# A change to a kernel

A Trainium2 kernel in Tile. Each change is traced through the code before it is run; then its result is given, and at the end why.

## The inputs

From the reference program:

~~~python
D_MODEL = 1024
BATCH = 1
SEQ = 1024
DEPTH = 2
N_MIXERS = 2
N_A_LAYERS = (DEPTH + 1) // 2
N_B_LAYERS = DEPTH // 2
NORM_EPS = 1e-5
D_FF = 4 * D_MODEL
N_MOD = 6
S5_WIDTH = D_MODEL
S5_GROUP = 16
S5_GROUPS = S5_WIDTH // S5_GROUP
S5_STATE = 64
S5_CHUNK = 128
S5_DT_MIN = 0.001
S5_DT_MAX = 0.1
M2_D_INNER = 2 * D_MODEL
M2_HEADDIM = 64
M2_HEADS = M2_D_INNER // M2_HEADDIM
M2_GROUPS = 4
M2_HPG = M2_HEADS // M2_GROUPS
M2_STATE = 128
M2_CONV = 4
M2_CHUNK = 128
M2_CONV_DIM = M2_D_INNER + 2 * M2_GROUPS * M2_STATE
M2_IN_DIM = M2_D_INNER + M2_CONV_DIM + M2_HEADS
M2_DT_MIN = 0.001
M2_DT_MAX = 0.1
kernel_name = 'hybrid_s5_ssd_adaln_trunk'
~~~

The reference program's inputs, by name, type and shape:

~~~text
x: float32 [1, 1024, 1024]
c: float32 [1, 1024]
ada_w: float32 [2, 1024, 6144]
ada_b: float32 [2, 6144]
norm_mix_g: float32 [2, 1024]
norm_mlp_g: float32 [2, 1024]
mlp_w1: float32 [2, 1024, 4096]
mlp_w2: float32 [2, 4096, 1024]
s5_w_in: float32 [1, 1024, 1024]
s5_lambda_re: float32 [1, 64, 64]
s5_lambda_im: float32 [1, 64, 64]
s5_log_dt: float32 [1, 64]
s5_b_re: float32 [1, 64, 64, 16]
s5_b_im: float32 [1, 64, 64, 16]
s5_c_re: float32 [1, 64, 16, 64]
s5_c_im: float32 [1, 64, 16, 64]
s5_d: float32 [1, 1024]
s5_w_glu: float32 [1, 1024, 2048]
s5_b_glu: float32 [1, 2048]
m2_w_in: float32 [1, 1024, 5152]
m2_conv_w: float32 [1, 4, 3072]
m2_conv_b: float32 [1, 3072]
m2_dt_bias: float32 [1, 32]
m2_a_log: float32 [1, 32]
m2_d: float32 [1, 32]
m2_norm_g: float32 [1, 2048]
m2_w_out: float32 [1, 2048, 1024]
final_norm_g: float32 [1024]
~~~

## The kernel

This version passes the check below. Parts that the changes do not touch are left out, as marked.

~~~python
import math
import struct
from contextlib import ExitStack
from types import SimpleNamespace
import concourse.bass as bass
import concourse.tile as tile
from concourse import mybir
from concourse.masks import make_identity
from concourse._compat import with_exitstack
F32 = mybir.dt.float32
F32R = mybir.dt.float32r
I32 = mybir.dt.int32
AF = mybir.ActivationFunctionType
ALU = mybir.AluOpType
PSUM = bass.MemoryType.PSUM
DRAM = bass.MemoryType.DRAM
P = 128
D = 1024
L = 1024
HT = 512
KT = D // P
EARLY = 5
DOWN = "b11", "t3", "t2", "b22", "t1", "t4", "b21"
UPS = 14
EPS = 1e-5
MAGIC = 12582912.0
TWO_PI = 6.283185
C_ADAB = 0
C_GMIX = 96
C_GMLP = 112
C_GFIN = 128
C_BGLU = 136
C_CONVW = 152
C_CONVB = 248
C_D = 272
C_NG = 288
C_N = 304
def bits(v):
    return struct.unpack("I", struct.pack("f", v))[0]
def unbits(v):
    return struct.unpack("f", struct.pack("I", v))[0]
def half_of(half):
    return slice(half * HT, half * HT + HT)
def blk(i, n=P):
    return slice(i * n, i * n + n)
def psum(K):
    K.turn += 1
    i = K.turn % (6 if K.wide else 4)
    if i >= 4:
        return K.pw.tile([P, 512], F32, tag="pw", name="pd")
    return (K.ps if i < 2 or not K.psb else K.psb).tile([P, 512], F32, tag="ps", name="pd")
def psw(K):
    return K.pw.tile([P, 512], F32, tag="pw", name="pm")
def tmp(K, name):
    return K.tmp.tile([P, 512], F32, tag="t", bufs=6, name=name)
def split(K, hi, lo, src):
    K.nc.scalar.copy(hi, src)
    K.nc.vector.tensor_tensor(lo, src, hi.bitcast(F32), op=ALU.subtract)
def unit(K, src, n=1024):
    return unit_of(K, unit_raw(K, src, n), n)
def unit_raw(K, src, n=1024):
    raw = K.raw.tile([P, 1024], F32, tag="raw", name="raw")[:, 0:n]
    K.nc.sync.dma_start(raw, src)
    return raw
def unit_of(K, raw, n=1024):
    K.wturn = (K.wturn + 1) % len(K.wring)
    wt = K.wring[K.wturn]
    hi = wt.tile([P, 1024], F32R, tag="whi", name="whi")[:, 0:n]
    lo = wt.tile([P, 1024], F32R, tag="wlo", name="wlo")[:, 0:n]
    split(K, hi, lo, raw)
    return hi, lo
def unit_ring(K, *pools):
    K.wring, K.wturn = list(pools), -1
def mm3(K, ps, terms, start=True, stop=True, more=False):
    n = len(terms)
    for i, (wh, wl, xh, xl) in enumerate(terms):
        K.nc.tensor.matmul(ps, wh, xh, start=start and i == 0, stop=False, skip_group_check=more)
        K.nc.tensor.matmul(ps, wh, xl, start=False, stop=False, skip_group_check=more)
        K.nc.tensor.matmul(ps, wl, xh, start=False, stop=stop and i == n - 1, skip_group_check=more)
def project(K, u, h, half, p=None, ks=range(KT)):
    p = p or psum(K)
    wh, wl = u
    terms = [(wh[:, blk(k)], wl[:, blk(k)], *h[k][half]) for k in ks]
    mm3(K, p, terms, ks[0] == 0, ks[-1] == KT - 1)
    return p
def rsqrt(K, y, v):
    V = K.nc.vector
    n = v.shape[1]
    i = K.tmp.tile([P, n], I32, tag="rsi", name="rsi")
    t = K.tmp.tile([P, n], F32, tag="rst", name="rst")
    V.tensor_scalar(i, v.bitcast(I32), 1, None, op0=ALU.logical_shift_right)
# ... lines 92 to 95 left out
        V.tensor_tensor(t, t, v, op=ALU.mult)
        V.scalar_tensor_tensor(y, t, 1.5, yy, op0=ALU.add, op1=ALU.mult)
        yy = y
def pss(K):
    return K.pss.tile([P, 512], F32, tag="pss", name="pn")
def spread(K, y, bank=pss):
    pb = bank(K)
    for j in range(4):
        K.nc.tensor.matmul(pb[:, blk(j)], y[:, j:j + 1].to_broadcast([P, P]), K.ident, start=True, stop=True)
    return pb
def rstd_half(K, xs, bank=pss, between=lambda: None):
    nc = K.nc
    ss = tmp(K, "ss")
    for k, xa in enumerate(xs):
        if k == 0:
            nc.scalar.activation(ss, xa, AF.Square)
        else:
            sq = tmp(K, "sq")
            nc.scalar.activation(sq, xa, AF.Square)
            nc.vector.tensor_tensor(ss, ss, sq, op=ALU.add)
    pt = pss(K)
    for j in range(4):
        nc.tensor.matmul(pt[:, j:j + 1], ss[:, blk(j)], K.ones, start=True, stop=True)
    v = K.tmp.tile([P, 4], F32, tag="rsv", name="rsv")
    nc.vector.tensor_scalar(v, pt[:, 0:4], 1.0 / D, EPS, op0=ALU.mult, op1=ALU.add)
    y = K.tmp.tile([P, 4], F32, tag="rsy", name="rsy")
    rsqrt(K, y, v)
    between()
    return spread(K, y, bank)
def rstd_first(K, x):
    nc = K.nc
    pr = [psw(K), psw(K)]
    for k in range(KT):
        for f in range(2):
            sq = tmp(K, "sq")
            nc.scalar.activation(sq, x[k][f], AF.Square)
            nc.tensor.matmul(pr[f][0:1], K.ones, sq, start=k == 0, stop=k == KT - 1)
    pt = columns(K, pr, 8)
    v = K.tmp.tile([P, 8], F32, tag="rfv", name="rfv")
    nc.vector.tensor_scalar(v, pt[:, 0:8], 1.0 / D, EPS, op0=ALU.mult, op1=ALU.add)
    y = K.tmp.tile([P, 8], F32, tag="rfy", name="rfy")
    rsqrt(K, y, v)
    return [spread(K, y[:, f * 4:f * 4 + 4], psw) for f in range(2)]
def norm_steps(K, x, half, each, bank, order):
    nc = K.nc
    ss = K.br.tile([P, HT], F32, tag="ss", name="ss", bufs=1)
    for n, k in enumerate(order):
        if n == 0:
            nc.scalar.activation(ss, x[k][half], AF.Square)
        else:
            sq = tmp(K, "sq")
            nc.scalar.activation(sq, x[k][half], AF.Square)
            nc.vector.tensor_tensor(ss, ss, sq, op=ALU.add)
        yield
    yield
    pt = bank(K)
    for j in range(4):
        nc.tensor.matmul(pt[:, j:j + 1], ss[:, blk(j)], K.ones, start=True, stop=True)
    v = K.tmp.tile([P, 4], F32, tag="rsv", name="rsv")
    nc.vector.tensor_scalar(v, pt[:, 0:4], 1.0 / D, EPS, op0=ALU.mult, op1=ALU.add)
    y = K.tmp.tile([P, 4], F32, tag="rsy", name="rsy")
    rsqrt(K, y, v)
    for _ in range(4):
        yield
    pb = spread(K, y, bank)
    yield
    for k in order:
        each(k, pb)
        yield
def norm_tile(K, x, h, pb, G, sh):
    t = tmp(K, "nt")
    K.nc.vector.scalar_tensor_tensor(t, x, G, pb, op0=ALU.mult, op1=ALU.mult)
    shift_split(K, t, h, sh)
def shift_split(K, t, h, sh):
    hi, lo = h
    K.nc.scalar.activation(hi, t, AF.Identity, bias=sh)
    K.nc.vector.scalar_tensor_tensor(lo, t, sh, hi.bitcast(F32), op0=ALU.add, op1=ALU.subtract)
def h_tile(K, k, half, s, dtype=F32R):
    nm = f"h{k}{half}{'hl'[s]}"
    return K.hp.tile([P, HT], dtype, tag=nm, name=nm)
def h_half(K, h, half):
    for k in range(KT):
        h[k][half] = (h_tile(K, k, half, 0), h_tile(K, k, half, 1))
def h_new():
    return [[None, None] for _ in range(KT)]
def x_tiles(pool, order=range(KT)):
    x = h_new()
    for k in order:
        for f in range(2):
            x[k][f] = pool.tile([P, HT], F32, tag=f"x{k}{f}", name=f"x{k}{f}")
    return x
def x_load(K, x, src, ks=range(KT)):
    for k in ks:
        for f in range(2):
            K.nc.sync.dma_start(x[k][f], src[k, :, half_of(f)])
def together(main, other, ratio):
    for _ in main:
        for _ in range(ratio):
            next(other, None)
def drain(gen):
    for _ in gen:
        pass
def mod_rows(K, pool, c):
    nc = K.nc
    t = K.raw.tile([P, 1024], F32, tag="raw", name="craw")
    nc.sync.dma_start(t, c.to_broadcast([P, D]))
    K.cond = pool.tile([P, D], F32, name="cond")
    nc.scalar.activation(K.cond, t, AF.Tanh, scale=0.5)
    nc.vector.scalar_tensor_tensor(K.cond, K.cond, 1.0, t, op0=ALU.add, op1=ALU.mult)
def mod_setup(K):
    nc = K.nc
    cc, tc = K.tmp.tile([P, 8], F32, tag="cc", name="cc"), K.tmp.tile([P, 8], F32, tag="ct", name="ct")
    nc.scalar.dma_start(cc, K.io.ccol)
    nc.scalar.activation(tc, cc, AF.Tanh, scale=0.5)
    K.condc = K.const.tile([P, 8], F32, name="condc")
    nc.vector.scalar_tensor_tensor(K.condc, tc, 1.0, cc, op0=ALU.add, op1=ALU.mult)
    K.mod = K.const.tile([P, 96], F32, name="mod")
    K.G = K.const.tile([P, 32], F32, name="G")
def mod_block(K, ada, i, j):
    nc = K.nc
    o = i * 48 + j * 8
    acc = K.tmp.tile([P, 8], F32, tag="macc", name="macc")
    for k in range(8):
        mod_dot(K, ada[i, j * 8 + k], acc[:, k:k + 1])
        if k < 7:
            yield
    m = K.mod[:, o:o + 8]
    nc.vector.scalar_tensor_tensor(
        m, acc, 0.5, K.cst[:, C_ADAB + o:C_ADAB + o + 8], op0=ALU.mult, op1=ALU.add
    )
    if j in (1, 4):
        s = i * 2 + (j == 4)
        g0 = (C_GMLP if j == 4 else C_GMIX) + i * 8
        nc.vector.scalar_tensor_tensor(
            K.G[:, s * 8:s * 8 + 8], m, 1.0, K.cst[:, g0:g0 + 8], op0=ALU.add, op1=ALU.mult
        )
    yield
def mod_dot(K, w, acc):
    pool, bufs = (K.adap, K.nada) if K.adap else (K.raw, 4)
    r = pool.tile([P, 1024], F32, tag="ada" if K.adap else "raw", name="ada", bufs=bufs)
    K.nc.sync.dma_start(r, w)
    K.nc.vector.scalar_tensor_tensor(r, r, 1.0, K.cond, op0=ALU.mult, op1=ALU.mult, accum_out=acc)
def columns(K, rows, n):
    nc = K.nc
    row = K.wt.tile([P, 1024], F32, tag="whi", name="row")
    for f, r in enumerate(rows):
        nc.scalar.copy(row[0:1, half_of(f)], r[0:1])
    pt = pss(K)
    for j in range(n):
        nc.tensor.matmul(pt[:, j:j + 1], row[0:1, blk(j)], K.ones[0:1], start=True, stop=True)
    return pt
def mod_first(K):
    nc, V, io = K.nc, K.nc.vector, K.io
    def tile():
        return K.adap.tile([P, 1024], F32, tag="ada", name="ada", bufs=K.nada)
    blocks, rows = [], []
    for j in range(4):
        t = tile().rearrange("p (k c) -> p k c", k=2)
        nc.sync.dma_start(t, io.ada0[2 * j:2 * j + 2, :, 0:HT].rearrange("k p c -> p k c"))
        blocks.append(t)
    for i in list(range(4, 16)):
        t = tile()
        nc.sync.dma_start(t, io.ada[0, i])
        rows.append((i, t))
    pr = psum(K)
    for k in range(KT):
        nc.tensor.matmul(
            pr[0:1], K.condc[:, k:k + 1], blocks[k // 2][:, k % 2], start=k == 0, stop=k == KT - 1
        )
    pt = columns(K, [pr], 4)
    acc = K.tmp.tile([P, 16], F32, tag="mac0", name="mac0", bufs=1)
    for i, r in rows:
        V.scalar_tensor_tensor(r, r, 1.0, K.cond, op0=ALU.mult, op1=ALU.mult, accum_out=acc[:, i:i + 1])
    for n, (src, a, b) in enumerate(((pt, 0, 4), (acc, 4, 8), (acc, 8, 16))):
        V.scalar_tensor_tensor(
            K.mod[:, a:b], src[:, a:b], 0.5, K.cst[:, C_ADAB + a:C_ADAB + b], op0=ALU.mult, op1=ALU.add
        )
    V.scalar_tensor_tensor(
        K.G[:, 0:8], K.mod[:, 8:16], 1.0, K.cst[:, C_GMIX:C_GMIX + 8], op0=ALU.add, op1=ALU.mult
    )
def mod_gate(K, ada, k):
    V = K.nc.vector
    acc = K.tmp.tile([P, 1], F32, tag="mac1", name="mac1")
    mod_dot(K, ada[0, 16 + k], acc)
    m = K.mod[:, 16 + k:17 + k]
    V.scalar_tensor_tensor(m, acc, 0.5, K.cst[:, C_ADAB + 16 + k:C_ADAB + 17 + k], op0=ALU.mult, op1=ALU.add)
    V.tensor_scalar(K.g1h[:, k:k + 1], m, 0.5, None, op0=ALU.mult)
def mods(K, ada, i, js):
    for j in js:
        yield from mod_block(K, ada, i, j)
def modv(K, i, j):
    return K.mod[:, i * 48 + j * 8:i * 48 + j * 8 + 8]
def up_save(K, x, half, save):
    for k in range(KT):
        K.nc.gpsimd.dma_start(save[k, :, half_of(half)], x[k][half])
def up_first(K, x, G, sh, save):
    nc, V = K.nc, K.nc.vector
    h = h_new()
    h_half(K, h, 0)
    up_save(K, x, 0, save)
    pb = rstd_half(K, [x[k][0] for k in range(KT)])
    for k in range(KT):
        t, (hi, lo) = x[k][0], h[k][0]
        V.scalar_tensor_tensor(t, t, G[:, k:k + 1], pb, op0=ALU.mult, op1=ALU.mult)
        nc.scalar.activation(hi, t, AF.Identity, bias=sh[:, k:k + 1])
        V.scalar_tensor_tensor(lo, t, sh[:, k:k + 1], hi.bitcast(F32), op0=ALU.add, op1=ALU.subtract)
    return SimpleNamespace(b11=[h[k][0] for k in range(4)], b21=[h[4 + k][0] for k in range(4)])
def up_second(K, pan, pool, x, G, sh, save):
    nc, V = K.nc, K.nc.vector
    def panel(nm):
        return [
            tuple(pool.tile([P, HT], F32R, tag=f"{nm}{j}{s}", name=f"{nm}{j}{s}") for s in "hl") for j in range(4)
        ]
    pan.b22 = [(h_tile(K, 4 + j, 1, 0), h_tile(K, 4 + j, 1, 1)) for j in range(4)]
    pan.t1 = [(h_tile(K, j, 1, 0), h_tile(K, j, 1, 1)) for j in range(4)]
    pan.t4, pan.t3, pan.t2 = panel("t4"), panel("t3"), panel("t2")
    up_save(K, x, 1, save)
    dsh = K.tmp.tile([P, 4], F32, tag="dsh", name="dsh")
    V.tensor_tensor(dsh, sh[:, 4:8], sh[:, 0:4], op=ALU.subtract)
    pb = rstd_half(K, [x[k][1] for k in range(KT)])
    for _ in range(4):
        yield
    for j in range(4):
        t11, t12, t21, t22 = x[j][0], x[j][1], x[4 + j][0], x[4 + j][1]
        for k in (j, 4 + j):
            V.scalar_tensor_tensor(x[k][1], x[k][1], G[:, k:k + 1], pb, op0=ALU.mult, op1=ALU.mult)
        V.tensor_tensor(t11, t12, t11, op=ALU.subtract)
        t2 = tmp(K, "t2")
# ... lines 324 to 343 left out
def of_pair(m):
    i = m // 2 * 4 + m % 2
    return i, i + 2
class Up:
    def __init__(self, K, w1, bscr, sscr, cscr):
        self.K, self.w1, self.bscr, self.sscr, self.cscr = K, w1, bscr, sscr, cscr
    def bank(self, m):
        K = self.K
        return (K.ps if m % 4 < 2 else K.psb).tile([P, 512], F32, tag="ps", name="px")
    def second_bank(self):
        return self.K.pw.tile([P, 512], F32, tag="pw", name="pv")
    def product(self, p, u, o, panel, start):
        w = [a[:, o:o + HT] for a in u]
        mm3(self.K, p, [(w[0][:, blk(j)], w[1][:, blk(j)], *panel[j]) for j in range(4)], start, more=True)
    def held(self, p, name, to=None):
        t = tmp(self.K, name)
        if to is None:
            self.K.nc.scalar.copy(t, p)
        else:
            self.K.nc.vector.tensor_tensor(t, to, p, op=ALU.add)
        return t
    def act(self, t, p=None, on_act=False):
        nc = self.K.nc
        if p is not None:
            nc.vector.tensor_tensor(t, t, p, op=ALU.add)
        if on_act:
            nc.scalar.activation(t, t, AF.Relu)
            nc.scalar.activation(t, t, AF.Square)
        else:
            nc.vector.scalar_tensor_tensor(t, t, 0.0, t, op0=ALU.max, op1=ALU.mult)
        return t
    def put(self, nm, m, t):
        self.K.nc.gpsimd.dma_start(self.bscr[DOWN.index(nm)][m // 2][m % 2], t)
    def minus(self, nm, m, a, b, to=None):
        t = to if to is not None else self.K.to.tile([P, HT], F32, tag="tt", name="tt", bufs=4)
        self.K.nc.vector.tensor_tensor(t, a, b, op=ALU.subtract)
        self.put(nm, m, t)
        return t
    def early(self, m, pan):
        nc = self.K.nc
        u0 = unit(self.K, self.w1[of_pair(m)[0]])
        X, Z = self.bank(m), self.second_bank()
        self.product(X, u0, 0, pan.b11, True)
        s1 = self.held(X, "s1")
        nc.gpsimd.dma_start(self.sscr[m], s1)
        self.product(Z, u0, HT, pan.b21, True)
        nc.gpsimd.dma_start(self.cscr[m], self.act(self.held(Z, "s1z", s1), None, True))
    def sums(self, m, pool, late):
        K, V, g = self.K, self.K.nc.vector, SimpleNamespace(m=m)
        r0, r1 = g.raws = [unit_raw(K, self.w1[i]) for i in of_pair(m)]
        g.u0 = unit_of(K, r0) if late else None
        a22 = pool.tile([P, 1024], F32R, tag="br", name="a22", bufs=2)
        g.a22 = a22[:, 0:HT], a22[:, HT:]
        split(K, *g.a22, r1[:, HT:])
        V.tensor_tensor(r1[:, HT:], r1[:, 0:HT], r1[:, HT:], op=ALU.add)
        V.tensor_tensor(r1[:, 0:HT], r0[:, 0:HT], r1[:, 0:HT], op=ALU.subtract)
        V.tensor_tensor(r0[:, 0:HT], r1[:, HT:], r0[:, 0:HT], op=ALU.subtract)
        V.tensor_tensor(r0[:, HT:], r0[:, HT:], r0[:, 0:HT], op=ALU.subtract)
        return g
    def units(self, g):
        g.u1 = unit_of(self.K, g.raws[0])
        g.u2 = unit_of(self.K, g.raws[1])
    def begin(self, g, pan):
        K, m = self.K, g.m
# ... lines 408 to 423 left out
    def middle(self, g, pan):
        K, m = self.K, g.m
        if not g.u0:
            g.b12 = self.K.to.tile([P, HT], F32, tag="b12", name="b12", bufs=2)
            K.nc.sync.dma_start(g.b12, self.cscr[m])
        self.product(g.X, g.u2, HT, pan.t1, False)
        g.b21 = self.act(g.s7, g.X, not g.u0)
        self.put("b21", m, g.b21)
        self.product(g.W, g.a22, 0, pan.t4, False)
        g.b22 = self.act(g.s2, g.W, not g.u0)
        self.put("b22", m, g.b22)
        self.minus("t3", m, g.b22, g.b12)
    def last(self, g, pan):
        self.product(g.X, g.u1, HT, pan.b22, False)
    def finish(self, g):
        K, m = self.K, g.m
        if g.s is None:
            b11 = K.to.tile([P, HT], F32, tag="b12", name="r", bufs=2)
            K.nc.scalar.activation(b11, g.X, AF.Relu)
            self.act(b11)
        else:
            b11 = self.act(g.s, g.X, True)
        self.put("b11", m, b11)
        t1 = self.minus("t1", m, g.b12, b11, g.b12)
        t2 = self.minus("t2", m, g.b22, t1)
        self.minus("t4", m, g.b21, t2)
def mlp_down(K, pool, x, bscr, w2, gate, xscr, mid, extra):
    nc, V = K.nc, K.nc.vector
    held = [h_tile(K, p % 8, 0, p // 8, F32) for p in range(16)]
    A11, A12, A21, A22 = range(4)
    def block(s, a, i):
        return w2[s, i, :, a * 256:a * 256 + 256].rearrange("i p c -> p i c")
    def raw_w(q, s, after):
# ... lines 457 to 464 left out
        for a in ((A21,), (A22,), (A12,), (A21, A22), (A22,), (A12,))[q - 1]:
            t = K.raw.tile([P, 1024], F32, tag="raw", name="raw")
# ... lines 467 to 471 left out
    def raw_b(q, s):
        if q == 0:
            t = K.raw.tile([P, 1024], F32, tag="raw", name="br")
        else:
            t = (K.wz, pool)[s // 2 % 2].tile([P, 1024], F32, tag="br", name="br", bufs=2)
        t = t.rearrange("p (a t) -> p a t", a=2)
        nc.sync.dma_start(t, bscr[q][s].rearrange("a p t -> p a t"))
        return t
    def split_w(q, s, raw):
        wt = K.wring[(K.wturn + 1) % len(K.wring)]
# ... lines 482 to 486 left out
        K.wturn = (K.wturn + 1) % len(K.wring)
        hi = wt.tile([P, 1024], F32R, tag="whi", name="whi")
        lo = wt.tile([P, 1024], F32R, tag="wlo", name="wlo")
# ... lines 490 to 497 left out
    def split_w3(s, raw):
        for j in range(2):
            c = half_of(j)
            V.tensor_tensor(raw[:, c], raw[:, c], held[2 * s + j], op=ALU.subtract)
    def split_b(s, t):
        b = []
        for j in range(2):
            k = (2 * s + j) % 8
            b.append((h_tile(K, k, 1, 0), h_tile(K, k, 1, 1)))
            split(K, *b[j], t[:, j])
        return b
    steps = [(q, s) for q in range(7) for s in range(8)]
    raws, ready = {}, {}
    def load(n, after=None):
        if n < len(steps):
            raws[n] = raw_w(*steps[n], after), raw_b(*steps[n])
    def prepare(n):
        if n < len(steps):
            q, s = steps[n]
            w, b = raws.pop(n)
            if q == 3:
                split_w3(s, w[0])
            ready[n] = split_w(q, s, w), split_b(s, b)
    def evacuate(q, i, p):
        def add(m, f):
            V.scalar_tensor_tensor(x[m][f], p, gate[:, m:m + 1], x[m][f], op0=ALU.mult, op1=ALU.add)
        a, b = 2 * i, 2 * i + 1
        for m, f in (
            ((a, 1),), ((b, 0), (b, 1)), ((b, 1),), ((a, 0),), ((b, 0), (a, 0)), ((b, 1),), ((a, 1),)
        )[q]:
            add(m, f)
    def banks(q):
        if q in (0, 6):
            return [(K.ps if i < 2 else K.psb).tile([P, HT], F32, tag="ps", name="py") for i in range(4)]
        if q in (1, 3, 5):
            return [psw(K) if i < 3 else pss(K) for i in range(4)]
# ... lines 534 to 538 left out
    X = None
    back = [(k, 1) for k in range(0, KT, 2)] + [(k, f) for k in range(1, KT, 2) for f in range(2)]
    back += [(k, 0) for k in range(0, KT, 2)]
    for n, (q, s) in enumerate(steps):
# ... lines 543 to 552 left out
        if s == 0:
            X = X if q == 4 or q == 2 else banks(q)
            if q == 0:
                first = X
            if q in (2, 4):
                X = first
# ... lines 559 to 568 left out
        if q == 4 and s == 7:
            norms = mid(0, lambda K: K.ps.tile([P, 512], F32, tag="ps", name="pn"), range(KT))
# ... lines 571 to 593 left out
def accumulate(K, us, a, f, m, x, gate, to=None):
    p = psum(K)
    wh, wl = us[m // 2]
    o = (m % 2) * 4
    mm3(K, p, [(wh[:, blk(o + k)], wl[:, blk(o + k)], *a[f, k]) for k in range(4)])
    o = (to or x)[m][f]
    K.nc.vector.scalar_tensor_tensor(o, p, gate[:, m:m + 1], x[m][f], op0=ALU.mult, op1=ALU.add)
def exp_acc(K, pool, x, n, minus_one=False):
    V = K.nc.vector
    def T(nm, dt=F32):
        return pool.tile([P, n], dt, tag=f"ea_{nm}{n}", bufs=1, name=f"ea_{nm}")
# ... lines 605 to 607 left out
    V.tensor_scalar(k, xc, 1.4426950408889634, MAGIC, op0=ALU.mult, op1=ALU.add)
    V.tensor_scalar(k, k, MAGIC, None, op0=ALU.subtract)
# ... lines 610 to 612 left out
    V.tensor_scalar(p, r, fact[8], None, op0=ALU.mult)
    for i in range(7, 0, -1):
        V.scalar_tensor_tensor(p, p, fact[i], r, op0=ALU.add, op1=ALU.mult)
    V.tensor_scalar(k, k, 127.0, None, op0=ALU.add)
    V.tensor_copy(ki, k)
    V.tensor_scalar(ki, ki, 23, None, op0=ALU.logical_shift_left)
    s = ki.bitcast(F32)
    V.tensor_tensor(p, p, s, op=ALU.mult)
    V.tensor_tensor(e, p, s, op=ALU.add)
# ... lines 622 to 626 left out
def sines(K, out, t, turn, bias, u):
    V = K.nc.vector
    V.tensor_scalar(u, t, turn, MAGIC, op0=ALU.add, op1=ALU.add)
    V.scalar_tensor_tensor(u, u, MAGIC, t, op0=ALU.subtract, op1=ALU.subtract)
    K.nc.scalar.activation(out, u, AF.Sin, bias=bias, scale=-TWO_PI)
def s5_tables(K, keep, pool, Lm):
    nc, V, S = K.nc, K.nc.vector, SimpleNamespace()
    def T(nm, n=64):
        return pool.tile([P, n], F32, name=nm, tag=nm, bufs=1)
    def KT_(nm, n=64):
        return keep.tile([P, n], F32, name=nm, tag=nm, bufs=1)
# ... lines 638 to 643 left out
        V.tensor_scalar(b, t, TWO_PI, None, op0=ALU.mult)
        o[nm] = (t, b)
    S.sgn, S.nsgn, S.quarter = KT_("sgn", 1), KT_("nsgn", 1), KT_("quarter", 1)
# ... lines 647 to 652 left out
    V.tensor_tensor(a, re, dt, op=ALU.mult)
    V.tensor_tensor(th, im, dt, op=ALU.mult)
# ... lines 655 to 657 left out
    V.tensor_scalar(k, k, MAGIC, None, op0=ALU.subtract)
# ... lines 659 to 665 left out
    mag = pool.tile([P, 64, 9], F32, name="mag", tag="mag", bufs=1)
# ... lines 667 to 672 left out
    S.rho = KT_("rho")
    V.tensor_copy(S.rho, mag[:, :, 8])
    it = pool.tile([P, 132], I32, name="iti", tag="iti", bufs=1)
    nc.gpsimd.iota(it, pattern=[[1, 132]], base=0, channel_multiplier=0)
    S.iota = KT_("iota", 132)
    V.tensor_copy(S.iota, it)
    ph = pool.tile([P, 64, 9], F32, name="ph", tag="ph", bufs=1)
# ... lines 680 to 685 left out
    S.R = []
    for nm in "12":
        r = keep.tile([P, 64, 9], F32, name="R" + nm, tag="R" + nm, bufs=1)
        u = pool.tile([P, 64, 9], F32, name="su", tag="su", bufs=1)
        sines(K, r, ph, *o[nm], u)
        V.tensor_tensor(r, r, mag, op=ALU.mult)
        S.R.append(r)
    S.phi, kk = KT_("phi"), T("phik")
    V.tensor_scalar(kk, rt, 8.0, MAGIC, op0=ALU.mult, op1=ALU.add)
    V.tensor_scalar(kk, kk, MAGIC, None, op0=ALU.subtract)
    V.scalar_tensor_tensor(S.phi, rt, 8.0, kk, op0=ALU.mult, op1=ALU.subtract)
    s2, nr, ni = T("s2"), T("nr"), T("ni")
    nc.scalar.activation(s2, rt, AF.Sin, scale=TWO_PI / 2)
    nc.scalar.activation(ni, rt, AF.Sin, scale=TWO_PI)
    V.tensor_tensor(s2, s2, s2, op=ALU.mult)
    V.tensor_tensor(s2, s2, m1, op=ALU.mult)
    V.scalar_tensor_tensor(nr, s2, -2.0, em1, op0=ALU.mult, op1=ALU.add)
    V.tensor_tensor(ni, ni, m1, op=ALU.mult)
    den, t = T("den"), T("dent")
    V.tensor_tensor(den, re, re, op=ALU.mult)
    V.tensor_tensor(t, im, im, op=ALU.mult)
    V.tensor_tensor(den, den, t, op=ALU.add)
    V.reciprocal(den, den)
    S.q, S.qx = [keep.tile([P, 2, 64], F32, name=nm, tag=nm, bufs=1) for nm in ("q", "qx")]
    for i, (x1, y1, op) in enumerate(((nr, ni, ALU.add), (ni, nr, ALU.subtract))):
        q, t2 = S.q[:, i], T(f"qt{i}")
        V.tensor_tensor(q, x1, re, op=ALU.mult)
        V.tensor_tensor(t2, y1, im, op=ALU.mult)
        V.tensor_tensor(q, q, t2, op=op)
        V.tensor_tensor(q, q, den, op=ALU.mult)
    V.tensor_scalar(S.qx[:, 0], S.q[:, 1], -1.0, None, op0=ALU.mult)
    V.tensor_copy(S.qx[:, 1], S.q[:, 0])
    S.d = KT_("s5d")
    nc.sync.dma_start(S.d[0:16], K.io.s5_d)
    return S
def s5_front(K, S, pool, outp, m):
    nc, V, io = K.nc, K.nc.vector, K.io
    def TT(o, a, b, op):
        V.tensor_tensor(o, a, b, op=op)
    def T(shape, tag, bufs=1):
        return pool.tile(shape, F32, name=tag, tag=tag, bufs=bufs)
    BC = T([P, 4, 8, 16], "BC", 2)
# ... lines 728 to 735 left out
    nc.scalar.activation(Cs, Cs, AF.Identity, scale=S.sgn)
    def cplx(out, X, Y1, Y2, qs):
        sh = [P, 4, 16, 8]
        t = T(sh, "ct")
        out = out[:, qs]
        TT(out, X[:, 0, qs].unsqueeze(3).to_broadcast(sh), Y1[:, qs].unsqueeze(2).to_broadcast(sh), ALU.mult)
        TT(t, X[:, 1, qs].unsqueeze(3).to_broadcast(sh), Y2[:, qs].unsqueeze(2).to_broadcast(sh), ALU.mult)
        TT(out, out, t, ALU.add)
    R1, R2 = [r[:, gs, :] for r in S.R]
    G = SimpleNamespace()
    G.ET = outp.tile([P, 8, 16, 8], F32, name="ET", tag="ET", bufs=2)
    G.Fa = outp.tile([P, 8, 16, 8], F32, name="Fa", tag="Fa", bufs=3)
# ... lines 748 to 757 left out
    kp = K.raw.tile([P, 1024], F32, tag="raw", name="kp")[0:16].rearrange("p (t g h) -> p t g h", t=8, g=8)
    for qd in range(2):
        qs = blk(qd, 4)
        cplx(G.ET, bb, R1[:, :, 7::-1], R2[:, :, 7::-1], qs)
        cplx(G.Fa, Cs, R1[:, :, 1:9], R2[:, :, 1:9], qs)
        pk, p0 = pss(K), pss(K)
        for g in range(4):
            gg = qd * 4 + g
            nc.tensor.matmul(p0[0:16, blk(g, 16)], G.ET[:, gg, :, 7], F0[:, gg], start=True, stop=True)
            nc.tensor.matmul(
                pk[0:16, blk(g)], G.ET[:, gg, :, 7], G.Fa[:, gg].rearrange("p h t -> p (h t)"), start=True, stop=True
            )
        TT(kp[:, 0, qs], dI[:, qs], p0[0:16, 0:64].rearrange("p (g h) -> p g h", g=4), ALU.add)
        pk4 = pk[0:16, :].rearrange("p (g h t) -> p t g h", g=4, t=8)
        nc.scalar.copy(kp[:, 1:8, qs, :], pk4[:, 0:7])
    ks = K.kscr[m % 2]
    row = ks[:, :, 0:1024]
    skew = bass.AP(tensor=row.tensor, offset=row.offset, ap=[[8 * 2048, 16], [2048 + 128, 8], [1, 1024]])
    nc.gpsimd.dma_start(skew, kp.rearrange("p t g h -> p (t g h)").unsqueeze(1).to_broadcast([16, 8, 1024]))
    return G
def s5_back(K, S, G, pool, outp, m):
    nc, V = K.nc, K.nc.vector
    def T(shape, tag, bufs=1):
        return pool.tile(shape, F32, name=tag, tag=tag, bufs=bufs)
    def O(shape, tag, bufs=2):
        return outp.tile(shape, F32, name=tag, tag=tag, bufs=bufs)
    M = T([P, 1024], "M")
    nc.gpsimd.dma_start(M, K.kscr[m % 2][:, :, 0:1024].rearrange("h s x -> (h s) x"))
    G.M = O([P, 8, 16, 8], "Mp")
    nc.scalar.copy(G.M, M.rearrange("p (t g h) -> p g h t", t=8, g=8))
    G.Fb = O([P, 8, 16, 8], "Fb")
    nc.gpsimd.dma_start(G.Fb[0:64], G.Fa[64:128])
    nc.gpsimd.dma_start(G.Fb[64:128], G.Fa[0:64])
    G.E = O([P, 8, 192], "E")
    for qd in range(2):
        qs = blk(qd, 4)
        pe = pss(K)
        for g in range(4):
            nc.tensor.transpose(pe[:, blk(g)], G.ET[:, qd * 4 + g].rearrange("p h s -> p (h s)"), K.ident)
        pe3 = pe.rearrange("p (g s) -> p g s", g=4)
        nc.scalar.copy(G.E[:, qs, 0:128], pe3)
        nc.scalar.copy(G.E[:, qs, 128:192], pe3[:, :, 0:64])
    t, u = T([P, 8, 128], "tph"), T([P, 8, 128], "su")
    for g in range(8):
        nc.scalar.activation(t[:, g, :], S.iota[:, 0:128], AF.Identity, scale=S.phi[:, m * 8 + g:m * 8 + g + 1])
    V.tensor_scalar(u, t, MAGIC, None, op0=ALU.add)
    V.scalar_tensor_tensor(u, u, MAGIC, t, op0=ALU.subtract, op1=ALU.subtract)
    nc.scalar.activation(t, u, AF.Abs)
    G.co, G.si = [], []
    for qd in range(2):
        qs = blk(qd, 4)
        co, si = O([P, 4, 128], "co", 3), O([P, 4, 128], "si", 3)
        nc.scalar.activation(si, u[:, qs], AF.Sin, scale=S.nsgn)
        nc.scalar.activation(co, t[:, qs], AF.Sin, scale=-TWO_PI, bias=S.quarter)
        G.co.append(co)
        G.si.append(si)
def s5_uproj(K, h, w):
    nc = K.nc
    def put(us, f, p):
        nc.scalar.copy(us[:, :, blk(f, 64)], p.rearrange("p (c s) -> p s c", s=8))
    def new():
        return K.raw.tile([P, 1024], F32, tag="raw", name="us").rearrange("p (s c) -> p s c", s=8)
    u = [unit(K, w[0]), unit(K, w[1])]
    p = [psum(K), psum(K)]
    for k in range(KT):
        for i in range(2):
            project(K, u[i], h, 0, p[i], [k])
    both = [new(), new()]
    for i in range(2):
        put(both[i], 0, p[i])
    yield
    for i in range(2):
        put(both[i], 1, project(K, u[i], h, 1))
        nc.scalar.dma_start(K.uscr[i], both[i])
        if i == 0:
            ahead = unit(K, w[2])
        yield
    for m in range(2, KT):
        u = ahead
        if m < KT - 1:
            ahead = unit(K, w[m + 1])
        us = new()
        for f in range(2):
            put(us, f, project(K, u, h, f))
            if f == 0:
                yield
        nc.scalar.dma_start(K.uscr[m], us)
        yield
def s5_main(K, S, G, outp, m):
    nc, V = K.nc, K.nc.vector
    def TT(o, a, b, op):
        V.tensor_tensor(o, a, b, op=op)
    def quad(t):
        return t.rearrange("p (g c) -> p g c", g=4)
    U = outp.tile([P, 8, 128], F32, tag="U", name="U", bufs=2)
    nc.sync.dma_start(U, K.uscr[m].rearrange("(g h) s c -> (h s) g c", h=16))
    for qd in range(2):
        g0 = m * 8 + qd * 4
        qs = blk(qd, 4)
        p1, p2 = psw(K), psw(K)
        for g in range(4):
            gg = qd * 4 + g
            nc.tensor.matmul(p1[:, blk(g)], G.E[:, gg, 0:128], U[:, gg, :], start=True, stop=True)
            nc.tensor.matmul(p2[:, blk(g)], G.E[:, gg, 64:192], U[:, gg, :], start=True, stop=True)
        qa, qb = quad(tmp(K, "qa")), quad(tmp(K, "qb"))
        TT(qa, quad(p1), G.co[qd], ALU.mult)
        TT(qb, quad(p2), G.si[qd], ALU.mult)
        TT(qa, qa, qb, ALU.add)
        for g in range(4):
            V.tensor_tensor_scan(
                qb[:, g, :], S.rho[:, g0 + g:g0 + g + 1].to_broadcast([P, 128]), qa[:, g, :], 0.0,
                op0=ALU.mult, op1=ALU.add,
            )
# ... lines 871 to 873 left out
        py = psw(K)
# ... lines 875 to 887 left out
def s5_gather(K, g, m):
    nc, V = K.nc, K.nc.vector
    t = K.raw.tile([P, 1024], F32, tag="raw", name="gfm").rearrange("p (t c) -> p t c", t=8)
    nc.sync.dma_start(t, K.gscr[m].rearrange("g h t c -> (g h) t c"))
    for f in range(2):
        g[m][f] = (h_tile(K, m, f, 0), h_tile(K, m, f, 1))
        hi, lo = [a.rearrange("p (c t) -> p t c", t=8) for a in g[m][f]]
        src = t[:, :, blk(f, 64)]
        nc.scalar.copy(hi, src)
        V.tensor_tensor(lo, src, hi.bitcast(F32), op=ALU.subtract)
def glu_units(K, w, m):
    return [unit(K, w[i]) for i in (m, 8 + m)]
def glu(K, x, src, g, w, us, begun, ada, mid):
    nc, V = K.nc, K.nc.vector
    bg = K.cst[:, C_BGLU:C_BGLU + 16]
# ... lines 903 to 924 left out
def ssd_setup(K, keep, pool, h):
    nc, V, S, io = K.nc, K.nc.vector, SimpleNamespace(), K.io
    def TT(o, a, b, op):
        V.tensor_tensor(o, a, b, op=op)
    def T(nm, sh=(P, 256), dt=F32):
        return pool.tile(list(sh), dt, name=nm, tag=nm, bufs=1)
    def KP(nm, sh=(P, 256)):
        return keep.tile(list(sh), F32, name=nm, tag=nm, bufs=1)
    S.tri = KP("tri", (P, P))
    V.memset(S.tri, 1.0)
    nc.gpsimd.affine_select(
        S.tri, S.tri, pattern=[[1, P]], compare_op=ALU.is_ge, fill=0.0, base=0, channel_multiplier=-1
    )
    ones = T("ones", (P, P))
# ... lines 939 to 951 left out
    pt = psum(K)
# ... lines 953 to 960 left out
    V.tensor_scalar(z, e, 2.0, None, op0=ALU.add)
# ... lines 962 to 967 left out
    V.scalar_tensor_tensor(p, p, 2.0, z, op0=ALU.add, op1=ALU.mult)
    S.dt = KP("dt")
    V.scalar_tensor_tensor(S.dt, v, 0.0, p, op0=ALU.max, op1=ALU.add)
# ... lines 971 to 979 left out
    pc, pr = psum(K), psum(K)
# ... lines 981 to 984 left out
    S.cs, S.ncs, S.cdec, S.ddt = KP("cs"), KP("ncs"), KP("cdec"), KP("ddt")
# ... lines 986 to 991 left out
    rows = T("rows")
# ... lines 993 to 996 left out
def ssd_proj(K, pool, h, g):
    nc, V, io = K.nc, K.nc.vector, K.io
    def start(i):
        cr = pool.tile([P, 3 + L], F32, tag="cr", name="cr", bufs=2)
        acc = pool.tile([P, L], F32, tag="cacc", name="cacc", bufs=2)
        V.memset(cr[:, 0:3], 0.0)
        return i, unit(K, io.w_xbc[i]), cr, acc
    def half(t, f):
        i, u, cr, acc = t
        p = project(K, u, h, f)
        nc.scalar.copy(cr[:, 3 + f * HT:3 + f * HT + HT], p)
        nc.scalar.activation(acc[:, half_of(f)], p, AF.Identity, scale=K.cw[:, i, 3:4], bias=K.cb[:, i:i + 1])
# ... lines 1009 to 1022 left out
        i, u, cr, acc = t
# ... lines 1024 to 1041 left out
def ssd_group(K, S, pool, g):
    nc, V = K.nc, K.nc.vector
    dcol = K.cst[:, C_D:C_D + 16]
    def TT(o, a, b, op):
        V.tensor_tensor(o, a, b, op=op)
    def T(nm, sh, bufs=1):
        return pool.tile(sh, F32, name=nm, tag=nm, bufs=bufs)
# ... lines 1049 to 1059 left out
        px, pb = psw(K), psw(K)
# ... lines 1061 to 1067 left out
        Lm = T("L", [P, 8, P], 2)
# ... lines 1069 to 1084 left out
        py = psw(K)
# ... lines 1086 to 1127 left out
def ssd_out(K, x, src, gate, x1, mid):
    nc, V = K.nc, K.nc.vector
    ng = K.cst[:, C_NG:C_NG + 16]
    def begin(g):
        if g == 3:
            K.wturn = -1
        us = [unit(K, K.io.w_out[g * 4 + i]) for i in range(4)]
        v = K.tmp.tile([P, 8], F32, tag="ov", name="ov")
        y = K.tmp.tile([P, 8], F32, tag="oy", name="oy")
        V.tensor_scalar(v, K.ssq[:, blk(g, 8)], 1.0 / 512, 4 * EPS, op0=ALU.mult, op1=ALU.add)
        rsqrt(K, y, v)
        return g, us, y, {}
    def rows(t, f):
        g, _, y, _ = t
        pb = spread(K, y[:, f * 4:f * 4 + 4])
        for j in range(4):
            yr = tmp(K, "yr")
            nc.sync.dma_start(yr, K.yscr[g * 4 + j, :, half_of(f)])
            V.scalar_tensor_tensor(yr, yr, ng[:, g * 4 + j:g * 4 + j + 1], pb, op0=ALU.mult, op1=ALU.mult)
            yield j, yr
    def half(t, f, it=None):
        for j, yr in it or rows(t, f):
            t[3][f, j] = (h_tile(K, j, f, 0), h_tile(K, j, f, 1))
            split(K, *t[3][f, j], yr)
# ... lines 1152 to 1175 left out
def trunk(ctx: ExitStack, tc: tile.TileContext, io, out):
    nc = tc.nc
    K = SimpleNamespace(nc=nc, tc=tc, io=io, turn=-1, psb=None, wide=False, adap=None, nada=2, nact=7)
    def perm(name, **kw):
        return ctx.enter_context(tc.tile_pool(name=name, **kw))
    K.const = perm("const", bufs=1)
    K.tmp = perm("tmp", bufs=2)
    K.raw = perm("raw", bufs=4)
    K.wt = perm("wt", bufs=2)
    unit_ring(K, K.wt)
    K.pw = perm("pw", bufs=3, space=PSUM)
    K.hp = perm("hp", bufs=1)
    dr = perm("dr", bufs=1, space=DRAM)
    def scr(name, shape):
        return dr.tile(shape, F32, name=name)
    K.uscr = scr("uscr", [8, P, 8, 128])
    K.kscr = [scr(f"kscr{i}", [16, 8, 2048]) for i in range(2)]
    K.gscr = scr("gscr", [8, 8, 16, 8, 128])
    K.csr = scr("csr", [256, P])
    K.xscr = scr("xscr", [24, P, L])
    K.zscr = scr("zscr", [16, P, L])
    K.yscr = scr("yscr", [16, P, L])
    K.rscr = scr("rscr", [8, P, L])
# ... lines 1199 to 1202 left out
    def right(name, n=1):
        return tc.alloc_tile_pool(name=name, bufs=n, side="right", reuse_waits="tile")
    def banks(name, n):
        return tc.alloc_tile_pool(name=name, bufs=n, space=PSUM, reuse_waits="tile")
    def left(name, n=1):
        return tc.alloc_tile_pool(name=name, bufs=n, reuse_waits="tile")
    def mlp(i, x, xa, up, pan, gate, mid, cond=None, mods=(), gates=()):
# ... lines 1210 to 1212 left out
        for t in ("whi", "wlo"):
            K.wz.tile([P, 1024], F32R, tag=t, name=t, bufs=2)
# ... lines 1215 to 1217 left out
        for m in range(17):
            ahead = up.sums(m + 1, K.wz, m + 1 >= UPS) if m < 15 else None
            if now:
                up.begin(now, pan)
            if done:
                up.last(done, pan)
            if ahead:
                up.units(ahead)
            if done:
                up.finish(done)
            if now:
                up.middle(now, pan)
            if m >= 4:
                next(gates, None)
# ... lines 1232 to 1236 left out
        K.br = right("br" + str(i))
        K.adap = K.br if cond else None
        mlp_down(
            K, K.br, x, K.bscr[i], io.w2[i], gate, K.hscr[i], lambda *a: mid(x, *a), lambda: next(mods, None)
        )
        drain(mods)
# ... lines 1243 to 1246 left out
    K.wide = False
    K.ps, K.pss = banks("ps", 2), banks("pss5", 3)
    keep5 = tc.alloc_tile_pool(name="keep5", bufs=1, reuse_waits="tile")
    xp = right("x0")
    x0 = [xp.tile([P, 1024], F32, tag=f"x0{k}", name=f"x0{k}") for k in range(KT)]
    for k in range(KT):
        nc.sync.dma_start(x0[k], io.x[k])
    t5 = right("tab5")
    Lm = t5.tile([P, 3, 64], F32, name="lam", tag="lam", bufs=1)
    nc.scalar.dma_start(Lm, io.lam.rearrange("a p g -> p a g"))
    K.cst = K.const.tile([P, C_N], F32, name="cst")
    nc.scalar.dma_start(K.cst, io.cst)
    mod_setup(K)
    K.ident = K.const.tile([P, P], F32, name="ident")
    make_identity(nc, K.ident)
    K.ones = K.const.tile([P, 1], F32, name="ones")
    nc.vector.memset(K.ones, 1.0)
    K.g1h = K.const.tile([P, 8], F32, name="g1h")
    K.bgh = K.const.tile([P, 8], F32, name="bgh")
    nc.vector.tensor_scalar(K.bgh, K.cst[:, C_BGLU + 8:C_BGLU + 16], 0.5, None, op0=ALU.mult)
    conv = K.const.tile([P, 120], F32, name="conv")
    nc.vector.tensor_scalar(conv, K.cst[:, C_CONVW:C_CONVW + 120], 0.5, None, op0=ALU.mult)
    K.cw = conv[:, 0:96].rearrange("p (i t) -> p i t", t=4)
    K.cb = conv[:, 96:120]
    K.ssq = K.const.tile([P, 32], F32, name="ssq")
    mod_rows(K, xp, io.c)
    x = [[t[:, half_of(f)] for f in range(2)] for t in x0]
    K.adap, K.nada = right("md"), 8
    pb = rstd_first(K, x)
    mod_first(K)
    h = h_new()
    for f in range(2):
        h_half(K, h, f)
        for k in range(KT):
            nc.vector.scalar_tensor_tensor(x[k][f], x[k][f], K.G[:, k:k + 1], pb[f], op0=ALU.mult, op1=ALU.mult)
            shift_split(K, x[k][f], h[k][f], K.mod[:, k:k + 1])
    K.adap.release()
    K.adap, K.nada = None, 2
    S = s5_tables(K, keep5, t5, Lm)
    t5.release()
    xp.release()
    gen5 = right("gen5")
    main5 = right("main5")
    g = h_new()
    up = s5_uproj(K, h, io.s5_w_in)
    G = {}
    def front(m):
        if m < 8:
            G[m] = s5_front(K, S, gen5, main5, m)
    def back(m):
        if m < 8:
            s5_back(K, S, G[m], gen5, main5, m)
    next(up)
    next(up)
    next(up)
    z = tmp(K, "kz")[:, 0:448]
    nc.vector.memset(z, 0.0)
    for ks in K.kscr:
        before = ks[:, :, 0:896].rearrange("h s (r x) -> (h s) r x", r=2)
        nc.sync.dma_start(before, z.unsqueeze(1).to_broadcast([P, 2, 448]))
    front(0)
    back(0)
    front(1)
    for m in range(8):
        mn = s5_main(K, S, G[m], main5, m)
        next(mn)
        next(up, None)
        drain(mn)
        back(m + 1)
        front(m + 2)
        next(up, None)
        if m == 6:
            us = glu_units(K, io.s5_w_glu, 0)
    K.pss.release()
    K.psb, K.pss = banks("psb", 2), banks("pss", 1)
    for k in range(EARLY):
        s5_gather(K, g, k)
    begun = [[project(K, u, g, f, ks=range(EARLY)) for u in us] for f in range(2)]
    for p in (main5, gen5, keep5):
        p.release()
    K.wy, K.wx = left("wy"), left("wx0", 2)
    unit_ring(K, K.wt, K.wt, K.wx, K.wx, K.wy)
    K.wturn = 1
    us += glu_units(K, io.s5_w_glu, 1)
    for m in range(EARLY, KT):
        s5_gather(K, g, m)
    cond = right("cond")
    mod_rows(K, cond, io.c)
    K.wide = True
    xa = right("xa0")
    x = x_tiles(xa, range(KT - 1, -1, -1))
    mod0 = mods(K, io.ada, 0, (3, 4))
    def entry(i, x, G, sh):
        up = Up(K, io.w1[i], K.bscr[i], K.sscr, K.cscr)
        def mid(f):
            if f == 0:
                up.pan = up_first(K, x, G, sh, K.hscr[i])
            else:
                K.wx.release()
                K.tp = left("tp" + str(i))
                unit_ring(K, K.wt, K.wt, K.wy)
                m = 0
                for _ in up_second(K, up.pan, K.tp, x, G, sh, K.hscr[i]):
                    up.early(m, up.pan)
                    m += 1
                assert m == UPS
# ... lines 1353 to 1362 left out
    def mid(x, f, bank, order):
        G, sh = K.G[:, 16:24], modv(K, 1, 0)
        def each(k, pb):
            h1[k][f] = (h_tile(K, k, f, 0), h_tile(K, k, f, 1))
            norm_tile(K, x[k][f], h1[k][f], pb, G[:, k:k + 1], sh[:, k:k + 1])
            nc.gpsimd.dma_start(K.rscr[k, :, half_of(f)], x[k][f])
        return norm_steps(K, x, f, each, bank, order)
# ... lines 1370 to 1384 left out
    S = next(setup)
# ... lines 1386 to 1389 left out
    sp = right("ssd")
    def upto(pr, n):
        for left in pr:
            if left <= n:
                return
# ... lines 1395 to 1430 left out
    def final(x, f, bank, order):
        def each(k, pb):
            t = tmp(K, "ot")
            gf = K.cst[:, C_GFIN + k:C_GFIN + k + 1]
            nc.vector.scalar_tensor_tensor(t, x[k][f], gf, pb, op0=ALU.mult, op1=ALU.mult)
            nc.sync.dma_start(out[k, :, half_of(f)], t)
        return norm_steps(K, x, f, each, bank, order)
# ... lines 1438 to 1440 left out
def layout(i):
    import numpy as np
    def units(w):
        m = w.shape[1] // P
        return w.reshape(KT, P, m, P).transpose(2, 1, 0, 3).reshape(m, P, 1024)
    def pairs(w):
        n = w.shape[0] // 512
        return w.reshape(n, 4, P, 4, 2, P).transpose(0, 3, 2, 4, 1, 5).reshape(n, 4, P, 1024)
    def cols(v):
        return v.reshape(-1, P).T
    def both(a):
        return np.concatenate([a, a], axis=0)
    def states(re, im):
        o = np.stack([both(re.transpose(1, 0, 2)), both(im.transpose(1, 0, 2))], 1)
        return o.reshape(P, 2, 8, 8, 16).transpose(2, 0, 1, 3, 4)
# ... lines 1456 to 1490 left out
def kernel(**inputs):
# ... lines 1492 to 1497 left out
    for name, a in arrays.items():
        setattr(io, name, nc.dram_tensor(f"in_{name}", a.shape, mybir.dt.from_np(a.dtype), kind="ExternalInput").ap())
    out = nc.dram_tensor("out", (KT, P, L), F32, kind="ExternalOutput").ap()
# ... lines 1501 to 1505 left out
~~~

## The check

Each version is built for the chip and then run in the instruction-level simulator with its race detector on. The run must end, and the outputs must be finite and agree with the reference within bounds. A version can fail by a data race, a semaphore race, a deadlock, NaN or inf, wrong values, a read of memory that it has not written, or a refusal by the build. The simulator fills memory that was never written with NaN and refuses most reads of bytes that still belong to an earlier tile. Tile gives a tile its slot at its first write; tiles of one tag take their slots in the order in which the code first writes them, while other ready work may be reordered; a deadlock over slots is found when the kernel is built.

## Change 1, to the kernel above

~~~diff
--- before.py
+++ after.py
@@ -244,35 +244,53 @@
     for j in range(n):
         nc.tensor.matmul(pt[:, j:j + 1], row[0:1, blk(j)], K.ones[0:1], start=True, stop=True)
     return pt
-def mod_first(K):
+def mod_first(K, units):
     nc, V, io = K.nc, K.nc.vector, K.io
     def tile():
         return K.adap.tile([P, 1024], F32, tag="ada", name="ada", bufs=K.nada)
-    blocks, rows = [], []
+    blocks, rows = [], {}
     for j in range(4):
         t = tile().rearrange("p (k c) -> p k c", k=2)
         nc.sync.dma_start(t, io.ada0[2 * j:2 * j + 2, :, 0:HT].rearrange("k p c -> p k c"))
         blocks.append(t)
-    for i in list(range(4, 16)):
-        t = tile()
-        nc.sync.dma_start(t, io.ada[0, i])
-        rows.append((i, t))
+    gb, gh = [K.tmp.tile([P, 8], F32, tag=t, name=t, bufs=1) for t in ("fgb", "fgh")]
+    g0 = K.cst[:, C_GMIX:C_GMIX + 8]
+    V.scalar_tensor_tensor(gb, K.cst[:, C_ADAB + 8:C_ADAB + 16], 1.0, g0, op0=ALU.add, op1=ALU.mult)
+    V.tensor_scalar(gh, g0, 0.5, None, op0=ALU.mult)
+    for i in (8, 9, 10, 11):
+        rows[i] = tile()
+        nc.sync.dma_start(rows[i], io.ada[0, i])
+    units()
     pr = psum(K)
     for k in range(KT):
         nc.tensor.matmul(
             pr[0:1], K.condc[:, k:k + 1], blocks[k // 2][:, k % 2], start=k == 0, stop=k == KT - 1
         )
     pt = columns(K, [pr], 4)
+    V.scalar_tensor_tensor(
+        K.mod[:, 0:4], pt[:, 0:4], 0.5, K.cst[:, C_ADAB:C_ADAB + 4], op0=ALU.mult, op1=ALU.add
+    )
     acc = K.tmp.tile([P, 16], F32, tag="mac0", name="mac0", bufs=1)
-    for i, r in rows:
-        V.scalar_tensor_tensor(r, r, 1.0, K.cond, op0=ALU.mult, op1=ALU.mult, accum_out=acc[:, i:i + 1])
-    for n, (src, a, b) in enumerate(((pt, 0, 4), (acc, 4, 8), (acc, 8, 16))):
-        V.scalar_tensor_tensor(
-            K.mod[:, a:b], src[:, a:b], 0.5, K.cst[:, C_ADAB + a:C_ADAB + b], op0=ALU.mult, op1=ALU.add
-        )
-    V.scalar_tensor_tensor(
-        K.G[:, 0:8], K.mod[:, 8:16], 1.0, K.cst[:, C_GMIX:C_GMIX + 8], op0=ALU.add, op1=ALU.mult
-    )
+    def row(i):
+        if i not in rows:
+            rows[i] = tile()
+            nc.sync.dma_start(rows[i], io.ada[0, i])
+        r, a = rows[i], acc[:, i:i + 1]
+        V.scalar_tensor_tensor(r, r, 1.0, K.cond, op0=ALU.mult, op1=ALU.mult, accum_out=a)
+        if i < 8:
+            nc.scalar.activation(
+                K.mod[:, i:i + 1], a, AF.Identity, scale=0.5, bias=K.cst[:, C_ADAB + i:C_ADAB + i + 1]
+            )
+        else:
+            k = i - 8
+            nc.scalar.activation(
+                K.G[:, k:k + 1], a, AF.Identity, scale=gh[:, k:k + 1], bias=gb[:, k:k + 1]
+            )
+    for k in range(KT):
+        if k >= 4:
+            row(k)
+        row(8 + k)
+        yield k
 def mod_gate(K, ada, k):
     V = K.nc.vector
     acc = K.tmp.tile([P, 1], F32, tag="mac1", name="mac1")
@@ -811,13 +829,12 @@
         nc.scalar.activation(co, t[:, qs], AF.Sin, scale=-TWO_PI, bias=S.quarter)
         G.co.append(co)
         G.si.append(si)
-def s5_uproj(K, h, w):
+def s5_uproj(K, h, w, u):
     nc = K.nc
     def put(us, f, p):
         nc.scalar.copy(us[:, :, blk(f, 64)], p.rearrange("p (c s) -> p s c", s=8))
     def new():
         return K.raw.tile([P, 1024], F32, tag="raw", name="us").rearrange("p (s c) -> p s c", s=8)
-    u = [unit(K, w[0]), unit(K, w[1])]
     p = [psum(K), psum(K)]
     for k in range(KT):
         for i in range(2):
@@ -1271,24 +1288,26 @@
     K.ssq = K.const.tile([P, 32], F32, name="ssq")
     mod_rows(K, xp, io.c)
     x = [[t[:, half_of(f)] for f in range(2)] for t in x0]
+    S = s5_tables(K, keep5, t5, Lm)
     K.adap, K.nada = right("md"), 8
     pb = rstd_first(K, x)
-    mod_first(K)
-    h = h_new()
-    for f in range(2):
-        h_half(K, h, f)
-        for k in range(KT):
-            nc.vector.scalar_tensor_tensor(x[k][f], x[k][f], K.G[:, k:k + 1], pb[f], op0=ALU.mult, op1=ALU.mult)
-            shift_split(K, x[k][f], h[k][f], K.mod[:, k:k + 1])
+    h, u = h_new(), []
+    def norm(f, k):
+        h[k][f] = (h_tile(K, k, f, 0), h_tile(K, k, f, 1))
+        nc.vector.scalar_tensor_tensor(x[k][f], x[k][f], K.G[:, k:k + 1], pb[f], op0=ALU.mult, op1=ALU.mult)
+        shift_split(K, x[k][f], h[k][f], K.mod[:, k:k + 1])
+    for k in mod_first(K, lambda: u.extend(unit(K, io.s5_w_in[m]) for m in range(2))):
+        norm(0, k)
+    for k in range(KT):
+        norm(1, k)
     K.adap.release()
     K.adap, K.nada = None, 2
-    S = s5_tables(K, keep5, t5, Lm)
     t5.release()
     xp.release()
     gen5 = right("gen5")
     main5 = right("main5")
     g = h_new()
-    up = s5_uproj(K, h, io.s5_w_in)
+    up = s5_uproj(K, h, io.s5_w_in, u)
     G = {}
     def front(m):
         if m < 8:
~~~

### Trace

1. Hunks in order.
- `mod_first` becomes a generator taking `units`. New `fgb`/`fgh` tiles [P, 8] in `K.tmp`. Rows 8 to 11 are loaded first, `units()` is called, then the matmuls into `pr`, then `columns(K, [pr], 4)`. The remaining rows come one per trip.
- `mod_first` writes `K.G` columns by ScalarE directly and `K.mod` columns 4 to 7 likewise. `K.mod[:, 8:16]` is no longer written.
- `s5_uproj` takes `u` instead of making the two units itself.
- `trunk` calls `s5_tables` before the `md` pool, interleaves normalisation with `mod_first`, and passes `lambda: u.extend(unit(K, io.s5_w_in[m]) for m in range(2))`. Tags touched: `raw`, `whi`, `wlo`, `ada`, the `h..` tags.

2. Arithmetic of the new coefficients. The old G is `(mod + 1) * gmix` with mod = 0.5·acc + ada. The new form is acc·(0.5·gmix) + (ada + 1)·gmix, with `gh` and `gb` holding exactly those factors. The two agree up to rounding. `nc.scalar.activation` takes per-partition scale and bias, as the Trainium skill's ScalarE page says for ACTIVATE. `K.cst` is loaded earlier in `trunk`, so `gb` and `gh` read written bytes. This closes.

3. Is every G and shift column ready for its norm? Trip k=0: `row(8)` writes G column 0, then `yield 0` runs `norm(0, 0)` with `K.mod[:, 0:1]` from `pt`. Trip 4: `row(4)` writes mod column 4, `row(12)` writes G column 4, then `norm(0, 4)`. Trip 7: `row(7)`, `row(15)`, `norm(0, 7)`. The second half follows with every column written. The printed lines read `K.mod` 8 to 15 nowhere else: `modv` is called with (1, 0) in the printed parts, gates use 16 and up. Closed for the printed lines.

4. Do the `ada` slots circulate? `K.nada` is 8. Four blocks and rows 8 to 11 fill all eight. Trips 0 to 3 make no new tile. Trip 4 asks for rows 4 and 12, taking slots of blocks 0 and 1, whose readers are the `pr` matmuls. Those precede `columns`, and need `condc` and the loads only. Trips 5 to 7 ask for six more: two more blocks, then rows 8 to 11, whose in-place VectorE readers ran in trips 0 to 3. No cycle arises from this tag by itself.

5. `raw` tag. It has four slots. `craw` is read by `mod_rows` and released; the two units use one raw each and their `split` reads finish without `h`. No hold there.

6. The `whi` tag. `K.wt = perm("wt", bufs=2)` and `unit_ring(K, K.wt)` give one pool in the ring, so `unit_of` always takes `K.wt`. `columns` also takes from it: `row = K.wt.tile([P, 1024], F32, tag="whi", name="row")`. First writes of this tag in code order:
- W1: `row` in `rstd_first`, slot 0; readers are the column matmuls into `pt`.
- W2: `hi` of unit 0, from `units()`, slot 1.
- W3: `hi` of unit 1, slot 0 after W1's readers.
- W4: `row` in `mod_first`'s `columns(K, [pr], 4)`, which is after `units()`; it needs the slot of W2 or W3.

7. When do W2 and W3 become free? Their only readers are in `s5_uproj`, through `project(K, u[i], h, 0, p[i], [k])`, for k from 0 to 7 and i = 0, 1. That code traces after the whole norm loop, and its matmuls read `h[k][0]`. The last reader of unit 0's `hi` is later still, in the half 1 project, which reads `h[k][1]`.

8. What does `h[0][0]` need? `shift_split` reads `K.mod[:, 0:1]` as its shift. Those bytes are written by `V.scalar_tensor_tensor(K.mod[:, 0:4], pt[:, 0:4], ...)`, and `pt` is the bank returned by `columns`, filled by matmuls reading W4's `row[0:1, blk(j)]`. So W4 waits for release of W2 or W3; either release waits for all h matmuls; `h[0][0]` waits for `pt`; `pt` waits for W4. The cycle is closed.

9. Could reordering escape it, with W4 taking a slot before W2? Tiles of one tag are first written in code order, so W4 is behind W2 and W3. Could the scheduler delay W3? It still comes before W4, and W2 and W3 are both live then. Before the change W4 was written before any unit was made, so it took a slot freely; the moved `units()` is what alters this. Could the left-out lines of `trunk` around the scratch declarations widen the pool? `unit_ring` and `bufs=2` are printed; the four left-out lines fall among DRAM scratch declarations (`K.bscr`, `K.sscr`, `K.cscr`, `K.hscr` are used yet not printed elsewhere), though they are not seen.

10. Remaining places. `s5_tables` earlier: `Lm`, `keep5` and `io.s5_d` exist by then, and `K.io` too; the body is partly left out. The size of `t5` cannot be formed because `exp_acc` and `s5_tables` are partly left out, so a space refusal stays possible but unproved. Pool order on the right is `x0`, `tab5`, `md`, released in reverse, which is kept. `norm(0, k)` and `norm(1, k)` replace `h_half` with tiles of the same tags; nothing else differs.

11. PSUM. `rstd_first` returns `pb` in two `pw` slots of three after its `pr` pair, as before. `pr` in `mod_first` uses `psum(K)` with `K.psb` None, and `pt` one of three `pss5` slots. Their readers all precede the norms. No new bank is held.

12. Weighing. The `whi` cycle of steps 6 to 8 is certain on every schedule: two slots, two units held live until after `h`, and a `row` tile that `h` itself depends on. The build finds slot deadlocks, so it is met before any value is computed. A lack of space is the only rival that could come earlier, and the printed lines do not establish it. The forecast is a deadlock over the `whi` slots.

Verdict before the run: it deadlocks (chance of passing: 4 in 100).

### Result

The version deadlocked.

~~~text
DeadlockException: Deadlock detected!
Tile row_534 (needed by I-535, InstTensorCopy from kernel.py::242) is waiting for a slot of tag 'whi' of pool 'wt' (bufs=2); all of that tag's slots are held by whi_515, whi_521.
If the tiles on a line above must be live at the same time, raise bufs= for their tag or give some of them another tag.
  line 1520, in kernel: with tile.TileContext(nc) as tc:
~~~

## Trying a fix

Steps 6 to 8 found this: `row_534` is W4, and `whi_515` and `whi_521` are W2 and W3, the two units that `units()` now makes before `columns`. `row` needs a slot outside `whi`; the four `raw` slots have only early readers here, so the prefetch can stay.

~~~diff
--- before.py
+++ after.py
@@ -238,5 +238,5 @@
 def columns(K, rows, n):
     nc = K.nc
-    row = K.wt.tile([P, 1024], F32, tag="whi", name="row")
+    row = K.raw.tile([P, 1024], F32, tag="raw", name="row")
     for f, r in enumerate(rows):
         nc.scalar.copy(row[0:1, half_of(f)], r[0:1])
~~~

Both `columns` calls leave `whi`, so the two units may wait for `h` without holding up `pt`. The `raw` order becomes `craw`, `row`, two unit loads, `row`; the fifth reuses the slot of `craw`, whose readers need only the condition. The tag already has four slots of this size, so no space is added. What remains is a left-out line of `s5_tables` that might hold `raw`, or a left-out reader of `K.mod[:, 8:16]`; both seem unlikely. Chance of passing: 89 in 100.

The patched version passed the check.

The run confirms that the cycle is gone and that the early `s5_tables`, the shared `raw` slots and the direct writes of `K.G` pass together; nothing ran on a chip. The patch cures the fault for the check. It keeps the whole change and gives up little: the second `row` now needs a slot that one of the four earlier `raw` tiles has left, and the readers of all four end without `h`. A tag of its own, for more space, would also break this cycle; that was not run. The forecast's two risks about left-out lines were guesses and did not show.

## Why change 1 failed

The case is decided by Tile's stated rule that tiles of one tag are first written in code order, together with the two slots of `wt`. A tile that a later result needs may not wait for a slot when all the slots of its tag are held by tiles that stay live until that result.

Before the change, `s5_uproj` made the units after both `columns` calls, so the two `row` tiles took the two `whi` slots before any unit was written.

On a chip. The build stops while the instructions are being ordered, so no program exists and nothing reaches a chip.

The trace in hindsight. Steps 6 to 8 decided it: the order of first writes of `whi` around `units()`, and the path from `row` through `pt` and `K.mod` to `h`.

Step 1 is false in "The remaining rows come one per trip": trips 0 to 3 load none and trips 4 to 7 load two each, as step 4 counts. Step 7 is false in "Their only readers are in `s5_uproj`": the subtraction in `split` also reads `hi`, but it ends without `h`, so the cycle stands.

Step 10's space doubt rested on left-out lines of `s5_tables` and `exp_acc`; the patched version keeps the early `s5_tables` and was built, so the space sufficed. Step 9's doubt about a wider pool is settled by "bufs=2" in the message.

To carry over. When a change makes tiles earlier and holds them until a later result, list every other tile of the same pool and tag first written in between, and check whether that later result depends on one of them. Where it does, count the slots: the order deadlocks only if the held tiles leave that tile none.
